# A change to a kernel

A Trainium2 kernel in Tile. Each change is traced through the code before it is run; then its result is given, and at the end why.

## The inputs

From the reference program:

~~~python
D_MODEL = 2048
BATCH = 1
SEQ = 256
DEPTH = 2
N_MIXERS = 2
CONV_WIDTH = 31
SSM_GROUP = 16
SSM_GROUPS = D_MODEL // SSM_GROUP
SSM_STATE = 64
D_FF = 4 * D_MODEL
N_CONV_LAYERS = (DEPTH + 1) // 2
N_SSM_LAYERS = DEPTH // 2
EPS = 1e-6
DT_MIN = 1e-3
DT_MAX = 1e-1
kernel_name = "interleaved_conformer_conv_s5_hybrid"
_drawn_inputs = setup_inputs
def setup_inputs(seed: int = 0) -> dict:
    key = jax.random.key(seed)
    ks = jax.random.split(key, 24)
    f32 = jnp.float32
    D, NC, NS, G, P, C = D_MODEL, N_CONV_LAYERS, N_SSM_LAYERS, SSM_GROUPS, SSM_STATE, SSM_GROUP
    def nrm(k, shape, scale):
        return jax.random.normal(k, shape, f32) * scale
    x = jax.random.normal(ks[0], (BATCH, SEQ, D), f32)
    mix_norm = 1.0 + nrm(ks[1], (DEPTH, D), 0.02)
    conv_w_in = nrm(ks[2], (NC, D, 2 * D), D ** -0.5)
    conv_b_in = nrm(ks[3], (NC, 2 * D), 0.02)
    conv_dw = nrm(ks[4], (NC, CONV_WIDTH, D), CONV_WIDTH ** -0.5)
    conv_dw_b = nrm(ks[5], (NC, D), 0.02)
    conv_ln_g = 1.0 + nrm(ks[6], (NC, D), 0.02)
    conv_ln_b = nrm(ks[7], (NC, D), 0.02)
    conv_w_out = nrm(ks[8], (NC, D, D), D ** -0.5)
    conv_b_out = nrm(ks[9], (NC, D), 0.02)
    ssm_lambda_re = -0.5 + nrm(ks[10], (NS, G, P), 0.01)
    ssm_lambda_im = (math.pi * jnp.arange(P, dtype=f32))[None, None, :] + nrm(ks[11], (NS, G, P), 0.01)
    ssm_log_dt = jax.random.uniform(ks[12], (NS, G), f32, math.log(DT_MIN), math.log(DT_MAX))
    ssm_b_re = nrm(ks[13], (NS, G, P, C), (2 * C) ** -0.5)
    ssm_b_im = nrm(ks[14], (NS, G, P, C), (2 * C) ** -0.5)
    ssm_c_re = nrm(ks[15], (NS, G, C, P), P ** -0.5)
    ssm_c_im = nrm(ks[16], (NS, G, C, P), P ** -0.5)
    ssm_d = 1.0 + nrm(ks[17], (NS, D), 0.1)
    ssm_w_glu = nrm(ks[18], (NS, D, 2 * D), D ** -0.5)
    mlp_norm = 1.0 + nrm(ks[19], (DEPTH, D), 0.02)
    mlp_w_up = nrm(ks[20], (DEPTH, D, D_FF), D ** -0.5)
    mlp_w_down = nrm(ks[21], (DEPTH, D_FF, D), D_FF ** -0.5)
    final_norm = 1.0 + nrm(ks[22], (D,), 0.02)
    return {"x": x, "mix_norm": mix_norm,
            "conv_w_in": conv_w_in, "conv_b_in": conv_b_in, "conv_dw": conv_dw,
            "conv_dw_b": conv_dw_b, "conv_ln_g": conv_ln_g, "conv_ln_b": conv_ln_b,
            "conv_w_out": conv_w_out, "conv_b_out": conv_b_out,
            "ssm_lambda_re": ssm_lambda_re, "ssm_lambda_im": ssm_lambda_im,
            "ssm_log_dt": ssm_log_dt, "ssm_b_re": ssm_b_re, "ssm_b_im": ssm_b_im,
            "ssm_c_re": ssm_c_re, "ssm_c_im": ssm_c_im, "ssm_d": ssm_d,
            "ssm_w_glu": ssm_w_glu, "mlp_norm": mlp_norm, "mlp_w_up": mlp_w_up,
            "mlp_w_down": mlp_w_down, "final_norm": final_norm}
def setup_inputs(seed=0):
    import zlib
    import numpy as np
    out = dict(_drawn_inputs(seed))
    spreads = {}
    factors = {'mix_norm': 3.939,
     'conv_b_in': 4.318,
     'conv_ln_g': 3.927,
     'conv_ln_b': 4.791,
     'conv_b_out': 2.819,
     'ssm_lambda_re': 200.0,
     'ssm_log_dt': 24.584,
     'ssm_b_re': 28.112,
     'ssm_b_im': 29.056,
     'ssm_c_re': 27.32,
     'ssm_c_im': 28.224,
     'final_norm': 22.314,
     'conv_dw_b': 5.63,
     'mlp_norm': 4.579,
     'ssm_lambda_im': 8.0,
     'ssm_d': 6.454}
    for name, (base, spread) in spreads.items():
        noise = np.random.default_rng([zlib.crc32(name.encode()), seed]).standard_normal(out[name].shape)
        drawn = base * np.exp(spread * noise) if base else spread * noise
        out[name] = __import__('jax').numpy.asarray(drawn.astype(out[name].dtype))
    for name, factor in factors.items():
        out[name] = (out[name] * factor).astype(out[name].dtype)
    return out
~~~

## The kernel

This version passes the check below. Parts that the changes do not touch are left out, as marked.

~~~python
from contextlib import ExitStack, nullcontext
import math
import concourse.bass as bass
import concourse.tile as tile
from concourse import mybir
from concourse.masks import make_identity
from concourse._compat import with_exitstack
F32 = mybir.dt.float32
F32R = mybir.dt.float32r
AF = mybir.ActivationFunctionType
ALU = mybir.AluOpType
AX = mybir.AxisListType.X
PSUM = bass.MemoryType.PSUM
DRAM = bass.MemoryType.DRAM
P = 128
EPS = 1e-6
D = 2048
T = 256
KB = D // P
NB = T // P
NS = D // 512
TAPS = 31
PAD = TAPS - 1
G, ST, GC = 128, 64, 16
CH = 8
VW = PAD + T + 2
NQ = 4
EARLY = 4
PACKED = (12, 13, 14, 15)
URGENT = 300
class Trunk:
    def __init__(self, ctx, tc, a, out):
        self.tc, self.nc, self.a = tc, tc.nc, a
        self.out = out[0].rearrange("(b p) c -> p b c", p=P)
        self.DF = a["mlp_w_up"].shape[2]
        pool = lambda name, bufs, **k: ctx.enter_context(tc.tile_pool(name=name, bufs=bufs, **k))
        self.const = pool("const", 1)
        self.w = pool("w", 3)
        self.blk = pool("blk", 6)
        self.tmp = pool("tmp", 4)
        self.small = pool("small", 2)
        self.acc = pool("acc", 2, space=PSUM)
        self.ms = pool("ms", 4, space=PSUM)
        self.dram = pool("dram", 1, space=DRAM)
        self.steps = []
        self.pending = []
        self.bg = []
        self.rate = self.credit = 0
        self.raws, self.parts = {}, {}
# ... lines 50 to 55 stand in the diff
        return self.tmp.tile(shape, F32, tag="t4", name=name)
    def t2(self, shape, name="t2"):
        return self.tmp.tile(shape, F32, tag="t2", name=name, bufs=3)
    def bank(self, shape, name="bank"):
        return self.ms.tile(shape, F32, tag="ms", name=name)
    def acc2(self, name="acc"):
        return self.acc.tile([P, 2, 512], F32, tag="acc", name=name)
    def add(self, view, shape, consume, pre=None):
        self.steps.append((view, shape, consume, pre))
    def add_f(self, w2d, k0, c0, consume, pre=None):
        self.add(w2d[k0 * P:(k0 + 8) * P, c0:c0 + 256].rearrange("(k p) n -> p k n", p=P), [P, 8, 256], consume, pre)
    def add_t(self, w2d, k0, c0, consume, pre=None):
        self.add(w2d[k0 * P:(k0 + 4) * P, c0:c0 + 512].rearrange("(k p) n -> p k n", p=P), [P, 4, 512], consume, pre)
    def fetch(self, out, in_):
        with self.behind(self.fetched) if self.fetched is not None else nullcontext():
# ... lines 71 to 76 stand in the diff
        nk = shape[1] // 2
        k = slice(0, shape[1]) if half is None else slice(half * nk, half * nk + nk)
        if len(shape) == 4:
            for j in range(shape[2]):
                self.fetch(raw[:, k, j, :], view[:, k, j, :])
        else:
            self.fetch(raw[:, k], view[:, k])
        self.loaded = i + 1
    def split(self, h, urgent=True):
        i, half = divmod(h, 2)
        raw = self.raws[i] if half == 0 else self.raws.pop(i)
        nk = raw.shape[1] // 2
        sl = raw[:, half * nk:(half + 1) * nk]
        hi = self.w.tile([P, nk] + list(raw.shape[2:]), F32R, tag="hi", name="hi", bufs=4)
        lo = self.w.tile([P, nk] + list(raw.shape[2:]), F32R, tag="lo", name="lo", bufs=4)
        with self.tc.high_priority(offset=URGENT if urgent else 0):
            self.nc.scalar.activation(hi, sl, AF.Copy)
            eng = self.nc.gpsimd if i in self.pool_lo else self.nc.vector
            ins = eng.tensor_tensor(out=lo, in0=sl, in1=hi.bitcast(F32), op=ALU.subtract)
            if i in self.pool_lo:
                self.pool_ins = ins
        self.parts[h] = (hi, lo)
    def after(self, n, fn):
        self.pending.append([n, fn])
    def tick(self):
        for e in self.pending:
            e[0] -= 1
        due = [e for e in self.pending if e[0] <= 0]
        self.pending = [e for e in self.pending if e[0] > 0]
        for e in due:
            e[1]()
    def pop_bg(self, budget):
        self.credit += budget
        while self.credit > 0 and self.bg:
            c, fn = self.bg.pop(0)
            fn()
            self.credit -= c
        if not self.bg:
            self.credit = 0
    def flush(self):
        self.pop_bg(1e9)
        self.credit = 0
    def run_steps(self):
        n = 2 * len(self.steps)
        ns = 0
        for h in range(n):
            i, half = divmod(h, 2)
            _, _, consume, pre = self.steps[i]
            entering = i == self.barrier and half == 0
            if entering:
                pre()
                self.barrier = pre = None
            while self.loaded < min(len(self.steps), i + 4):
                self.load(self.loaded)
            if entering:
                with ExitStack() as es:
                    for ins in self.split_after:
                        es.enter_context(self.behind(ins))
                    while ns < h + 4:
                        self.split(ns, False)
                        ns += 1
            while ns < min(n, h + 4, n if self.barrier is None else 2 * self.barrier):
                self.split(ns)
                ns += 1
            if half == 0 and pre is not None:
                pre()
            hi, lo = self.parts.pop(h)
            consume(hi, lo, half)
            self.tick()
            self.pop_bg(self.rate)
        while self.pending:
            self.tick()
    def keep_warm(self, n, after):
        ps = self.bank([P, P], name="warm")
        with self.behind(after):
            for _ in range(n):
                self.nc.tensor.matmul(ps, lhsT=self.ident, rhs=self.ident, start=True, stop=True)
    def mm_f(self, accs, xT, hi, lo, k0, first, last):
        mm = self.nc.tensor.matmul
        for kk in range(4):
# ... lines 157 to 242 left out
    def setup(self):
        nc, a, const = self.nc, self.a, self.const
        m0 = self.small.tile([KB, P], F32, tag="dg", name="m0")
        nc.scalar.dma_start(out=m0, in_=a["mix_norm"][0].rearrange("(k p) -> k p", p=P))
# ... lines 247 to 260 left out
        nc.tensor.transpose(ps, m0, self.ident[0:KB, 0:KB])
# ... lines 262 to 301 left out
    def packed_taps(self):
        nc = self.nc
        n = len(PACKED)
        self.R = self.blk_tile([P, 3, 4, T + 28], name="R")
# ... lines 306 to 314 left out
        def block(dp, i):
            with self.behind(self.pool_ins):
# ... lines 317 to 320 left out
    def behind(self, ins):
        return self.tc.issue_after(getattr(ins, "ins", ins))
# ... lines 323 to 325 left out
    def conv_in(self):
# ... lines 327 to 331 left out
        for c in range(KB):
            for kc in range(2):
# ... lines 334 to 342 left out
                if c >= 2:
                    self.pool_lo.add(len(self.steps))
# ... lines 345 to 355 left out
        with self.tc.high_priority(offset=URGENT):
# ... lines 357 to 364 left out
    def depthwise_packed(self, c):
        nc = self.nc
        i = PACKED.index(c)
        R = self.R[:, i % 3]
        last = c == KB - 1
        if last:
            for r in range(4):
                for g in range(4):
                    o = R[32 * r:32 * r + 32, g, :]
# ... lines 374 to 379 left out
            self.warm = nc.scalar.activation(warm, R[:, 0, 0:1], AF.Silu)
        else:
            vd = self.dram.tile([P, VW], F32, name=f"vd{i}")
            nc.scalar.dma_start(out=vd, in_=self.vb(c))
            def fetch():
                for r in range(4):
                    nc.scalar.dma_start(out=R[32 * r:32 * r + 32],
                                        in_=vd.rearrange("(g c) t -> c g t", g=4)[:, :, r:r + T + 28])
            self.after(1, fetch)
        def products(ps, q0, q1):
            for q in range(q0, q1):
                for g in range(4):
                    nc.tensor.matmul(ps[32 * g:32 * g + 32, :], lhsT=self.wpk[:, i, 8 * g + q, :],
                                     rhs=R[:, g, 4 * q:4 * q + T], start=q == 0, stop=q == 7, skip_group_check=True)
# ... lines 394 to 450 left out
        if not all(i in self.fed for i in g):
# ... lines 452 to 470 left out
    def centre(self, c, n):
# ... lines 472 to 474 left out
        sq = self.t4([P, n, T], name="sq")
# ... lines 476 to 492 left out
    def ln_finish(self):
# ... lines 494 to 499 left out
        with self.tc.high_priority(offset=URGENT):
# ... lines 501 to 504 left out
        with self.behind(ins):
# ... lines 506 to 520 left out
        with self.behind(self.dg):
            centred(2)
            centred(4)
        for k0 in range(0, KB, 2):
            if k0 % 8 == 0:
                self.sT.append(self.blk_tile([P, 8, 2, T], F32R, name="sT"))
            for k, n in ((0, 1), (1, 1)) if k0 == 0 else ((k0, 2),):
                z = self.t2([P, n, T], name="z")
                ins = nc.vector.tensor_tensor(out=z, in0=self.cblks(k, n), in1=r[:, 0:1, :].broadcast_to([P, n, T]),
# ... lines 530 to 535 left out
            if k0 + 6 < KB:
                with self.behind(ins):
                    centred(k0 + 6)
    def conv_out(self):
# ... lines 540 to 552 left out
        for n in range(NS):
            for kc in range(4):
# ... lines 555 to 568 left out
                if n == 0 and kc < 2:
                    self.pool_lo.add(len(self.steps))
# ... lines 571 to 582 left out
    def mlp(self, layer, last_slice, hooks=None):
# ... lines 584 to 605 left out
        def down(s):
            for n in range(NS):
                by_block = layer == 1 and s == nsl - 1 and n == NS - 1
                for kc in range(2):
# ... lines 610 to 619 left out
                    def consume_by_block(hi, lo, half, kc=kc):
# ... lines 621 to 627 left out
                        def part(h, i):
                            with self.behind(self.mm_last):
# ... lines 630 to 644 left out
                    self.add_t(w_dn, s * 8 + kc * 4, n * 512, consume_by_block if by_block else consume,
                               (hooks or {}).get((nsl - 1 - s, n, kc)))
# ... lines 647 to 697 left out
    def ssm_prep(self):
# ... lines 699 to 702 left out
        self.Kd = self.dram.tile([G, GC, 15 * GC], F32, name="Kd")
        self.Vd = self.dram.tile([P, G, P], F32, name="Vd")
        self.Bd = self.dram.tile([G, 2, ST, GC], F32, name="Bd")
# ... lines 706 to 709 left out
        def loads():
            s["b"] = self.blk_tile([P, 4, ST * GC], name="bb")
# ... lines 712 to 717 left out
            s["g"] = self.tmp.tile([P, GC], F32, tag="g1", name="g1", bufs=1)
            nc.scalar.dma_start(out=s["g"], in_=a["mix_norm"][1].rearrange("(g c) -> g c", c=GC))
            z = self.t2([P, 512], name="zero")
            nc.vector.memset(z, 0.0)
            for h in range(4):
                dma(out=self.Kd[:, 4 * h:4 * h + 4, 0:7 * GC],
                    in_=z[:, 0:4 * 7 * GC].rearrange("g (c e) -> g c e", c=4))
            i3 = self.ident.rearrange("p (j t) -> p j t", t=CH)
            dtau = self.small.tile([P, CH], F32, tag="dtau", name="dtau", bufs=1)
            nc.vector.tensor_reduce(out=dtau, in_=i3.rearrange("p j t -> p t j"), axis=AX, op=ALU.add)
            self.rowsel = const.tile([P, CH, GC], F32, name="rowsel")
            nc.vector.tensor_copy(out=self.rowsel, in_=dtau[:, ::-1].unsqueeze(2).broadcast_to([P, CH, GC]))
# ... lines 730 to 733 left out
            nc.scalar.dma_start(out=dg[:, 1, 0:GC], in_=a["ssm_d"][0].rearrange("(g c) -> g c", c=GC))
            self.tt(dg[:, 0, 0:GC], dg[:, 1, 0:GC], s["g"], ALU.mult)
# ... lines 736 to 741 left out
        def anchored():
            with self.behind(self.pool_ins), self.behind(self.warm):
                loads()
        add(2, anchored)
        def base():
# ... lines 747 to 753 left out
            pw = s["pw"] = self.t4([P, 2, CH, ST], name="pw")
# ... lines 755 to 804 left out
            for d in range(1, CH):
# ... lines 806 to 808 left out
        def gains():
            b = s["b"].rearrange("g i (p c) -> g i p c", c=GC)
            gb = s["g"].unsqueeze(1).broadcast_to([P, ST, GC])
            kb = [s["k"][:, i, :].unsqueeze(2).broadcast_to([P, ST, GC]) for i in range(2)]
            t = self.t4([P, ST, GC], name="gt")
# ... lines 814 to 818 left out
        def wstage(d):
            if d == 0:
                s["ws"] = self.blk_tile([P, 2, GC, 2, ST], name="ws")
            ws = s["ws"][:, d % 2]
            b = s["b"].rearrange("g i (p c) -> g i c p", c=GC)
# ... lines 824 to 826 left out
            else:
                pw = [s["pw"][:, i, d - 1, :].unsqueeze(1).broadcast_to([P, GC, ST]) for i in range(2)]
                t = self.t4([P, GC, ST], name="wt")
                self.cmul(ws[:, :, 0, :], ws[:, :, 1, :], (b[:, 0], b[:, 1]), pw, t, self.ptt)
            dma(out=self.Wd[d * GC:(d + 1) * GC].rearrange("c g x -> g c x"), in_=ws.rearrange("g c i p -> g c (i p)"))
        for d in range(CH):
# ... lines 833 to 844 left out
        def turn(B):
            R = self.t4([P, 2, 16, 32], name="R")
            nc.gpsimd.memset(R[:, 0, :, 0], 1.0)
            nc.gpsimd.memset(R[:, 1, :, 0], 0.0)
            nc.gpsimd.tensor_copy(out=R[:, :, :, 1], in_=s["u"][:, :, 16 * B:16 * B + 16])
            t = self.t2([P, 16, 16], name="rt")
            for k in (1, 2, 4, 8, 16):
                n = min(k, 31 - k)
                lo = [R[:, i, :, 1:n + 1] for i in range(2)]
                by = [R[:, i, :, k:k + 1].broadcast_to([P, 16, n]) for i in range(2)]
                self.cmul(R[:, 0, :, k + 1:k + n + 1], R[:, 1, :, k + 1:k + n + 1], lo, by, t[:, :, 0:n], self.ptt)
            dma(out=self.Rd[:, B], in_=R.rearrange("p i g j -> p (i g j)"))
        for B in range(NQ):
            add(14, lambda B=B: turn(B))
        def powers():
            pw = s["pw"]
            pr, pi = s["pr"], s["pi"] = [self.t4([P, G, CH], name="pv") for _ in range(2)]
# ... lines 862 to 867 left out
            for d in range(1, CH):
# ... lines 869 to 871 left out
        def cload():
# ... lines 873 to 878 left out
            s["c12"] = self.blk_tile([P, 2, G, GC], name="c12")
# ... lines 880 to 890 left out
        def bload():
            s["bv"] = self.blk_tile([P, 2, 2048], name="bv")
            s["b"] = s["bv"][:, 0, :]
            for h in range(0, G, 32):
                dma(out=s["b"][:, h * GC:(h + 32) * GC].rearrange("p (g c) -> p g c", c=GC),
                    in_=self.Bd[h:h + 32].rearrange("g i p c -> (i p) g c"))
        add(6, bload)
        def vstage(k):
            vs = s["bv"][:, 1, 0:1152].rearrange("p (g d c) -> p g d c", d=9, c=GC)
            g = slice(8 * k, 8 * k + 8)
            c = [s["c12"][:, i, g, :].unsqueeze(2).broadcast_to([P, 8, 8, GC]) for i in range(2)]
            p = [s[x][:, g, :].unsqueeze(3).broadcast_to([P, 8, 8, GC]) for x in ("pr", "pi")]
            t = self.t4([P, 8, 8, GC], name="vt")
# ... lines 904 to 909 left out
        def kstage(k):
            vs = s["bv"][:, 1, 0:1152].rearrange("p (g x) -> p g x", x=9 * GC)
            bs = s["bv"].rearrange("p i x -> p (i x)")
            ps = self.bank([P, 2, P], name="kp")
            for gl in range(8):
                q, hh = gl % 4, gl // 4
                nc.tensor.matmul(ps[32 * q:32 * q + 32, hh, :], lhsT=bs[:, (8 * k + gl) * GC:(8 * k + gl + 2) * GC],
# ... lines 917 to 919 left out
            for j in range(2):
                self.stt(ks[:, j, 0:GC], self.m32[:, 0:GC], self.dgl[:, k, j:j + 1], ks[:, j, 0:GC], ALU.mult, ALU.add)
            kd = self.Kd.rearrange("(k h q) c e -> k q c h e", k=16, h=2, q=4)
            for q in range(NQ):
                dma(out=kd[k, q, :, :, 7 * GC:15 * GC], in_=ks[32 * q:32 * q + GC])
# ... lines 925 to 929 left out
    def ssm_slice(self, n):
        nc = self.nc
        if n == 0:
            self.ssq = self.new_ssq()
            self.chunks = []
            self.xJ = self.blk_tile([P, NQ, CH, P], name="xJ")
        self.sumsq(self.ssq, n, n == NS - 1)
        s = slice(n * 512, (n + 1) * 512)
        xsv = self.xs.rearrange("(b p) c -> p b c", p=P)
        nc.scalar.dma_start(out=xsv[:, :, s], in_=self.x[:, :, s])
        rows = self.xs.rearrange("(j t) c -> j t c", t=CH)
        for q in range(NQ):
            c0 = n * 512 + q * P
            self.xj = nc.gpsimd.dma_start(out=self.xJ[32 * q:32 * q + 32, n], in_=rows[:, :, c0:c0 + P])
        def chunks(late=None):
            xr = self.t4([P, 8, CH, GC], name="xr")
            o, x = xr.rearrange("p g t c -> p t g c")[:, ::-1], self.xJ[:, n].rearrange("p t (g c) -> p t g c", c=GC)
            if n < 2:
                nc.gpsimd.tensor_copy(out=o, in_=x)
            else:
                nc.scalar.activation(o, x, AF.Copy)
            if late is not None:
                late.append(lambda: transposes(xr))
            else:
                transposes(xr)
        def transposes(xr):
            for g in range(0, 8, 4):
                ps = self.bank([P, 4, P], name="ut")
                for gg in range(4):
                    nc.tensor.transpose(ps[:, gg, :], xr[:, g + gg].rearrange("p t c -> p (t c)"), self.ident)
                nc.scalar.activation(self.xJ[:, n, g:g + 4, :], ps, AF.Copy)
        self.chunks.append(chunks)
        if n < 2:
            self.after(4, chunks)
    def table(self, kind, B):
        if kind == "R":
            t = self.t4([P, 2, 16, 32], name="R")
            self.fetch(t.rearrange("p i g j -> p (i g j)"), self.Rd[:, B])
        else:
            t = self.blk_tile([P, 32, P], name=kind + "t")
        if kind in "WV":
            src = self.Wd if kind == "W" else self.Vd
            for h in range(0, 32, 16):
                self.fetch(t[:, h:h + 16, :], src[:, 32 * B + h:32 * B + h + 16, :])
        elif kind == "M":
            base = self.Kd[32 * B:32 * B + 32]
            for d in range(CH):
                self.fetch(t[d * GC:(d + 1) * GC], base[:, :, d * GC:d * GC + P].rearrange("g c x -> c g x"))
        self.tables[kind, B] = t
    def ssm_start(self):
        nc = self.nc
        r = self.rstd_tok(self.ssq)
        rs = self.small.tile([P, NB, 16], F32, tag="rs", name="rs", bufs=1)
        for b in range(NB):
            self.ts(rs[:, b], self.selj, r[:, b:b + 1], ALU.mult)
        ps = self.bank([P, 32], name="rj")
        self.keep_warm(18, self.mm_last)
        self.rj = nc.tensor.matmul(ps, lhsT=self.rowsel.rearrange("p t c -> p (t c)"),
                                   rhs=rs.rearrange("p b j -> p (b j)"), start=True, stop=True)
        self.rJ = self.small.tile([P, 32], F32, tag="rJ", name="rJ", bufs=1)
        self.scaled = nc.vector.tensor_copy(out=self.rJ, in_=ps)
        warm = self.small.tile([P, 1], F32, tag="ld", name="ld")
        with self.behind(self.sq):
            self.warm = nc.scalar.activation(warm, self.ones[:, 0:1], AF.Gelu_apprx_tanh)
        self.S = self.blk_tile([P, 4, 2, 16, 32], name="S")
        for i in range(2):
            nc.gpsimd.memset(self.S[:, i, :, :, 0], 0.0)
        self.X = {}
    def ssm_scale(self, B):
        with self.behind(self.scaled):
            for g in range(0, 8, 4):
                u = self.xJ[:, B, g:g + 4, :].rearrange("p g (q j) -> p (g q) j", j=32)
                self.scaled = self.nc.vector.tensor_tensor(out=u, in0=u, in1=self.rJ.unsqueeze(1).broadcast_to([P, 16, 32]),
                                                           op=ALU.mult)
    def ssm_front(self, B):
        nc = self.nc
        U = self.xJ[:, B]
        W = self.tables.pop(("W", B))
        X = self.t4([P, 2, 8, ST], name="X")
        for g in range(8):
            if g % 4 == 0:
                A = self.bank([P, 4, 2, ST], name="xw")
            for q in range(NQ):
                nc.tensor.matmul(A[32 * q:32 * q + 32, g % 4], lhsT=U[:, g, 32 * q:32 * q + 32],
# ... lines 1014 to 1019 stand in the diff
                self.xtr = nc.tensor.transpose(ps[i][:, g].rearrange("p q j -> p (q j)"),
                                    X[:, i, 2 * g:2 * g + 2, :].rearrange("p g x -> p (g x)"), self.ident)
        self.X[B] = ps
    def ssm_scan(self, B):
        nc = self.nc
        ps, R = self.X.pop(B), self.tables.pop(("R", B))
        S, t = self.S[:, B % 2], self.S[:, 2:4]
        m = self.t2([P, 16, 32], name="m")
        with self.behind(self.xj if B else self.pow_ins):
            nc.gpsimd.tensor_copy(out=m, in_=self.m8[:, 16 * B:16 * B + 16].unsqueeze(2).broadcast_to([P, 16, 32]))
            self.m0 = nc.gpsimd.memset(m[:, :, 0], 0.0)
        ps = [p.rearrange("p g q j -> p q g j")[:, :, :, 0:31] for p in ps]
        re = lambda x: x.rearrange("p (q g) j -> p q g j", q=NQ)[:, :, :, 1:32]
        c, s = re(R[:, 0]), re(R[:, 1])
        t1, t2 = re(t[:, 0, 0]), re(t[:, 1, 0])
        self.tt(re(S[:, 0]), c, ps[0], ALU.mult)
        self.tt(t1, s, ps[1], ALU.mult)
        self.tt(re(S[:, 1]), c, ps[1], ALU.mult)
        self.tt(t2, s, ps[0], ALU.mult)
        self.tt(re(S[:, 0]), re(S[:, 0]), t1, ALU.add)
        self.tt(re(S[:, 1]), re(S[:, 1]), t2, ALU.subtract)
        flat = lambda x: x.rearrange("p g j -> p (g j)")
        for i in range(2):
            nc.vector.tensor_tensor_scan(out=flat(S[:, i]), data0=flat(m), data1=flat(S[:, i]), initial=0.0,
                                         op0=ALU.mult, op1=ALU.add)
        b = lambda i: R[:, i].unsqueeze(1).broadcast_to([P, 2, 16, 32])
        self.tt(t[:, 0], b(0), S, ALU.mult)
        self.tt(t[:, 1], b(1), S, ALU.mult)
        SS = self.t4([P, 16, 2, 32], name="SS")
        for h in range(2):
            r = slice(64 * h, 64 * h + 64)
            self.tt(SS[0:64, :, h, :], t[r, 0, 0], t[r, 1, 1], ALU.subtract)
            self.scaled = nc.vector.tensor_tensor(out=SS[64:128, :, h, :], in0=t[r, 0, 1], in1=t[r, 1, 0], op=ALU.add)
        return SS
    def ssm_local(self, B):
        nc = self.nc
        M = self.tables.pop(("M", B))
        if B < 2:
            A = self.acc2()
            A = self.mv[B] = [A[:, h].rearrange("p (g t c) -> p g t c", g=4, c=GC) for h in range(2)]
        else:
            A = self.mv[B] = [self.bank([P, 4, CH, GC], name="mv") for _ in range(2)]
        U = self.xJ[:, B]
        for g in range(8):
            for q in range(NQ):
                self.mmm = nc.tensor.matmul(A[g // 4][32 * q:32 * q + 32, g % 4], lhsT=U[:, g, 32 * q:32 * q + 32],
                                 rhs=M[:, 8 * q + g, :], start=g % 4 == 0, stop=False, skip_group_check=True)
    def ssm_back(self, B):
        nc = self.nc
# ... lines 1069 to 1081 stand in the diff
            self.yT.append(self.blk_tile([P, 8, 2, T], F32R, name="yT"))
        Y = [self.bank([P, 4, P], name="yt") for _ in range(2)]
        for t in range(CH):
            self.yt = nc.tensor.transpose(Y[t // 4][:, t % 4], y[:, t].rearrange("p g c -> p (g c)"), self.ident)
        k = (B % 2) * 4
        for hh in range(2):
            src = Y[hh].rearrange("p t (q j) -> p q j t", q=NQ)
            hi, lo = (self.yT[-1][:, k:k + 4, i, :].rearrange("p q (j t) -> p q j t", t=CH)[:, :, :, 4 * hh:4 * hh + 4]
                      for i in range(2))
            self.yhi = self.hsplit(src, hi, lo)
    def glu(self):
        w = self.a["ssm_w_glu"][0]
        st = {}
        self.yT = []
        get = self.table
        def begin():
            self.mv = {}
            self.ssm_start()
            with self.behind(self.warm):
                self.chunks[2]()
            for B in range(3):
# ... lines 1103 to 1143 stand in the diff
                for h in (1, 0):
                    def consume(hi, lo, half, n=n, B=B, h=h):
                        if B == 0 and half == 0:
                            st[h] = self.acc2()
                            if n == 0 and h == 1:
                                st["ssq"] = self.new_ssq()
                        k0 = (B % 2) * 4 + half * 2
                        self.mm_t(st[h], lambda kk: self.yT[B // 2][:, k0 + kk], hi, lo,
                                  B == 0 and half == 0, B == NQ - 1 and half == 1)
                        if B == NQ - 1 and half == 1 and h == 1:
                            st["g"] = self.t4([P, NB, 512], name="sg")
                            self.nc.scalar.activation(st["g"], st[1], AF.Sigmoid)
                        if B == NQ - 1 and half == 1 and h == 0:
                            if n == 0:
                                self.new_hT()
                            self.glu_out(n, st[0], st["g"])
                            self.feed(n, st["ssq"], "mlp1")
                    pre = None
                    if n == 0:
                        self.pool_lo.add(len(self.steps))
                    if n == 0 and h == 1:
                        pre = begin if B == 0 else (lambda B=B: more(B))
                    self.add_t(w, B * 4, h * D + n * 512, consume, pre)
    def glu_out(self, n, val, g):
        s = self.x[:, :, n * 512:(n + 1) * 512]
        self.tt(g, val, g, ALU.mult)
        self.tt(s, s, g, ALU.add)
    def final_slice(self, n):
        nc = self.nc
        if n == 0:
            self.ssq = self.small.tile([P, NB, NS + 1], F32, tag="ssqF", name="ssqF", bufs=1)
            self.gF = self.blk_tile([P, D], name="gF")
            nc.gpsimd.dma_start(out=self.gF, in_=self.a["final_norm"].unsqueeze(0).broadcast_to([P, D]))
        s = slice(n * 512, (n + 1) * 512)
        self.sumsq(self.ssq, n)
        self.tt(self.x[:, :, s], self.x[:, :, s], self.gF[:, s].unsqueeze(1).broadcast_to([P, NB, 512]), ALU.mult)
    def final_add(self, b, i, c, acc):
        xc = self.x[:, b, D - 512 + c.start:D - 512 + c.stop]
        self.tt(xc, xc, acc, ALU.add)
        junk = self.t2([P, c.stop - c.start], name="junk")
        ssq = self.ssq[:, b, NS - 1 + i:NS + i]
        if i == 0:
            self.nc.scalar.activation(junk, xc, AF.Square, accum_out=ssq)
        else:
            self.nc.vector.scalar_tensor_tensor(out=junk, in0=xc, scalar=1.0, in1=xc, op0=ALU.mult, op1=ALU.mult,
                                                accum_out=ssq)
    def final_block(self, b):
        nc = self.nc
        n = NS - 1 + b
        s0 = self.small.tile([P, 1], F32, tag="ssa", name="ssa")
        nc.vector.tensor_reduce(out=s0, in_=self.ssq[:, b, 0:n], axis=AX, op=ALU.add)
        self.ts(s0, s0, 1.0 / D, ALU.mult, EPS, ALU.add)
        ss = self.small.tile([P, 1], F32, tag="ssb", name="ssb")
        ins = self.stt(ss, self.ssq[:, b, n:n + 1], 1.0 / D, s0, ALU.mult, ALU.add)
        r = self.small.tile([P, 1], F32, tag="rb", name="rb")
        nc.gpsimd.tensor_tensor(out=r, in0=ss, in1=self.mhalf[:, 0:1], op=ALU.pow)
        xc = self.x[:, b, D - 512:]
        with self.behind(ins):
            self.tt(xc, xc, self.gF[:, D - 512:], ALU.mult)
        for n in range(NS):
            s = slice(n * 512, (n + 1) * 512)
            xc = self.x[:, b, s]
            if n % 2:
                nc.scalar.activation(xc, xc, AF.Copy, scale=r)
            else:
                self.ts(xc, xc, r, ALU.mult)
            nc.sync.dma_start(out=self.out[:, b, s], in_=xc)
    def store_x(self, n):
        s = slice(n * 512, (n + 1) * 512)
        self.nc.sync.dma_start(out=self.out[:, :, s], in_=self.x[:, :, s])
    def build(self, stop=None):
        store = lambda n, *_: self.store_x(n)
        self.pool_lo = set()
        self.rate = 8
        self.conv_in()
        self.conv_out()
        self.setup()
        self.packed_taps()
        if stop == "conv":
            self.feed = store
# ... lines 1224 to 1230 left out
        def first():
            self.end_prep()
            self.table("W", 0)
        get = lambda *k: lambda: self.table(*k)
        self.mlp(0, self.ssm_slice, {(1, 0, 1): first, (1, 1, 1): get("W", 1), (1, 2, 1): get("M", 0), (0, 0, 0): get("V", 0),
                                     (0, 2, 0): get("R", 0), (0, 3, 0): get("R", 1)})
# ... lines 1237 to 1246 left out
def kernel(**inputs):
# ... lines 1248 to 1252 left out
    for name, value in inputs.items():
        a = np.ascontiguousarray(value)
        arrays[f"in_{name}_dram"] = a
        aps[name] = nc.dram_tensor(f"in_{name}_dram", a.shape, mybir.dt.from_np(a.dtype), kind="ExternalInput").ap()
    out = nc.dram_tensor("out_0_dram", _OUT[0], mybir.dt.from_np(np.dtype(_OUT[1])), kind="ExternalOutput").ap()
# ... lines 1258 to 1261 left out
~~~

## The check

Each version is built for the chip and then run in the instruction-level simulator with its race detector on. The run must end, and the outputs must be finite and agree with the reference within bounds. A version can fail by a data race, a semaphore race, a deadlock, NaN or inf, wrong values, a read of memory that it has not written, or a refusal by the build. The simulator fills memory that was never written with NaN and refuses most reads of bytes that still belong to an earlier tile. Tile gives a tile its slot at its first write; tiles of one tag take their slots in the order in which the code first writes them, while other ready work may be reordered; a deadlock over slots is found when the kernel is built. The race detector takes semaphore waits and drains, with what follows from them, as order. Queue order serves between TensorE's matmuls and transposes, except in the row-tile case below; on another engine it does not order a compute instruction's write after an earlier compute instruction's read, whatever the distance. It also counts as data races, when nothing orders them, two engines on one PSUM bank and 32-partition quadrant, reads included; two matmuls from different row tiles of one tiling mode into one bank and quadrant; and two Pool instructions in which different Q7 cores both read or both write the same 16 partitions, the cores being counted from each operand's start partition. A wait on an engine's compute instruction covers its earlier compute instructions. Most reads of SBUF or PSUM bytes last written under another tensor's name are refused, padding included.

## Change 1, to the kernel above

~~~diff
--- before.py
+++ after.py
@@ -50,6 +50,7 @@
         self.loaded = 0
         self.fetched = None
         self.barrier = None
+        self.before_load = {}
     def blk_tile(self, shape, dt=F32, name="blk"):
         return self.blk.tile(shape, dt, tag="blk", name=name)
     def t4(self, shape, name="t4"):
@@ -71,6 +72,8 @@
             self.fetched = self.nc.sync.dma_start(out=out, in_=in_)
     def load(self, i, half=None):
         view, shape, _, _ = self.steps[i]
+        for kind in self.before_load.pop(i, ()):
+            self.table(*kind)
         if not half:
             self.raws[i] = self.w.tile(shape, F32, tag="raw", name="raw", bufs=3)
         raw = self.raws[i]
@@ -1014,6 +1017,10 @@
                                  rhs=W[:, 8 * q + g, :], start=g % 4 == 0, stop=g % 4 == 3, skip_group_check=True)
             if g % 4 == 3:
                 self.xev = nc.scalar.activation(X[:, :, g - 3:g + 1, :].rearrange("p i g x -> p g i x"), A, AF.Copy)
+        self.X[B] = X
+    def ssm_turn(self, B):
+        nc = self.nc
+        X = self.X[B]
         ps = [self.bank([P, 4, NQ, 32], name="xtr") for _ in range(2)]
         for i in range(2):
             for g in range(4):
@@ -1069,13 +1076,13 @@
         SS = self.ssm_scan(B)
         V = self.tables.pop(("V", B))
         A = self.mv.pop(B)
-        y = self.t4([P, CH, 8, GC], name="y")
         if B == 0:
-            self.keep_warm(18, self.mmm)
+            self.keep_warm(9, self.mmm)
         for g in range(8):
             for q in range(NQ):
                 self.vmm = nc.tensor.matmul(A[g // 4][32 * q:32 * q + 32, g % 4], lhsT=SS[:, 4 * q + g // 2, g % 2, :],
                                  rhs=V[:, 8 * q + g, :], start=False, stop=g % 4 == 3, skip_group_check=True)
+        y = self.t4([P, CH, 8, GC], name="y")
         for g in (0, 4):
             nc.scalar.activation(y[:, :, g:g + 4, :].rearrange("p t g c -> p g t c"), A[g // 4], AF.Gelu_apprx_tanh)
         if B % 2 == 0:
@@ -1103,41 +1110,40 @@
                 self.ssm_scale(B)
             self.ssm_front(0)
             get("W", 2)
+            self.ssm_turn(0)
+            self.ssm_front(1)
             get("M", 1)
-            self.ssm_front(1)
+            self.ssm_turn(1)
             with self.behind(self.xtr):
                 self.ssm_local(0)
+            get("V", 1)
             xev, late = self.xev, []
             with self.behind(xev):
                 self.chunks[3](late)
+            with self.behind(self.mmm):
+                self.ssm_front(2)
             self.ssm_back(0)
+            get("R", 2)
+            get("W", 3)
+            self.turned = self.scaled
+            self.split_after = (xev, self.turned, self.m0)
+            with self.behind(self.vmm):
+                self.ssm_turn(2)
             with self.behind(self.vmm), self.behind(self.yhi):
                 late[0]()
-            self.turned = self.scaled
-            self.split_after = (xev, self.turned, self.m0)
-            get("V", 1)
-            with self.behind(self.yt):
-                self.ssm_front(2)
-            get("W", 3)
             with self.behind(self.yt):
                 self.ssm_local(1)
-            get("M", 2)
-            get("R", 2)
             self.ssm_back(1)
-            get("V", 2)
         def more(B):
             if B == 1:
                 self.ssm_scale(3)
                 self.ssm_front(3)
+                self.ssm_turn(3)
             if B < 3:
                 self.ssm_local(B + 1)
-            if B == 1:
-                get("M", 3)
-                get("R", 3)
-            if B < 3:
                 self.ssm_back(B + 1)
-            if B == 1:
-                get("V", 3)
+        self.before_load = {len(self.steps) + i: t for i, t in ((4, (("M", 2), ("V", 2))), (5, (("R", 3),)),
+                                                                (6, (("M", 3), ("V", 3))))}
         self.barrier = len(self.steps)
         for n in range(NS):
             for B in range(NQ):
~~~

### Trace

1. The diff, hunk by hunk:
   - `__init__` gains `self.before_load = {}`.
   - `load` pops that dict at step `i` and calls `self.table(*kind)` first. This touches tags `blk` and `t4` and the sync DMA queue.
   - `ssm_front` ends after evacuating `X` and stores `self.X[B] = X`. The new `ssm_turn` takes it back and does the transposes into two `ms` banks `xtr`.
   - `ssm_back`: the `y` tile call moves below the `vmm` matmuls, and `keep_warm` goes from 18 to 9.
   - `begin`: `front(2)` moves ahead of `back(0)`, `ssm_turn(2)` comes after it, and `late[0]()` follows that. V1, R2 and W3 are fetched at other points; M2 and V2 leave.
   - `more`: M3, R3 and V3 leave, and `ssm_turn(3)` is added.
   - `before_load` is filled with M2, V2 at +4, R3 at +5, and M3, V3 at +6.

2. Is each table in `self.tables` before its pop? The loop order is B, then h in (1, 0), so the barrier step b is B0h1, b+2 is B1h1 and b+4 is B2h1. `run_steps` keeps `loaded` up to `i + 4`. At i=b+1 it loads b+4, so M2 and V2 come first. At i=b+2 it loads b+5, so R3 comes before `pre`, because `load` precedes `pre()` for a non-barrier step. `more(1)` then pops W3, M2, R2 and V2, all present. At i=b+3 it loads b+6, giving M3 and V3. At i=b+4 `more(2)` pops M3, R3 and V3. `more(3)` skips everything by `B < 3`. Keys are absolute because `len(self.steps)` is taken in `glu` just before `self.barrier`. No KeyError arises.

3. Does `ssm_turn` see the right objects? `self.X[B]` holds the SBUF `X` until the turn. The context after the new function is the old tail, which ends `self.X[B] = ps`, so `ssm_scan` pops the PSUM pair. Each of the turns 0, 1, 2 and 3 runs once, before its scan. `nc` is defined in the new function. Closed.

4. `ms` has 4 slots. First writes in order: xw0 (2, released in turn), xtr0 (2), xw1 (2), xtr1 (2). Now xtr0 and xtr1 hold all four. `front(2)` asks for xw2 while the only releases are the reads of `ps` in `ssm_scan(0)`, which stands later in the code. Is that a cycle? The four multiplies of scan 0 need R0 and `S`, and write `S` only. They need no `ms` tile, and they precede SS0. They are ready work on VectorE, so xtr0 is released and xw2 gets its banks. `local(0)` uses `acc2`, not `ms`. No cycle at this point.

5. Onwards in `ms`: the warm bank takes a slot after an xw2 bank is evacuated by ACT, and is free after its matmuls. Y0 takes two beside xtr1 and is freed by `hsplit`. `ssm_turn(2)` then takes xtr2, so xtr1 and xtr2 hold four. `late[0]()` needs a `ut` bank, released only by `ssm_scan(1)`, later in the code. Scan 1's multiplies need R1, xtr1 and `S[:, 1]`. The scratch `S[:, 2:4]` was last read by scan 0's final subtract and add. None needs xr3 or `ut`, so they run, xtr1 goes free, and `ut` proceeds. Y1 follows.

6. `more(1)`: xw3 uses the two free banks, then xtr3 makes four with xtr2. `local(2)` wants two `mv` banks, which scan 2 frees by its multiplies; R2 is loaded, so this resolves. Y2 waits for the Gelu reads of `mv`. In `more(2)`, mv3 follows Y2's release, then scan 3 frees xtr3. Closed.

7. `t4` has 4 slots. Order: R0, xr1, R1, xr2, X0, X1, xr3, X2, SS0, y0, R2, SS1, y1, R3, X3 and so on.
   - At X2 the live ones are R0, R1 and xr3, so X2 is the fourth; its write needs xw2, which step 4 opens.
   - SS0 must then find a slot while X2 waits for turn 2, xr3 for late, and R1 for scan 1. Only R0 can go. Its last readers are the two products `self.tt(t[:, i], b(i), S, ...)`, written before SS0's first write. So SS0 takes R0's slot.
   - y0's first write is the Gelu, after all `vmm` reads of SS0, so SS0's slot is free by then.
   - R2 takes y0's slot after the `yt` transposes, or X2's after turn 2.
   - SS1 finds X2's slot, and y1 one of R1, SS1 or xr3.

   No cycle.

8. Is SS0 over R0 a race, VectorE reading then writing the same bytes? The slot comes by a release that depends on all accessors, and Tile emits the waits; the writes also follow `t`, which is computed from those reads. It closes on Tile's release, not on queue order.

9. `blk` has 6 slots, each of 16 KiB tiles. Before `begin` ends its first part: xJ, W0, W1, M0, V0, S.
   - W2 takes W0's after `front(0)`, M1 takes W1's after `front(1)`, and V1 takes M0's after `local(0)`.
   - yT0 takes W2's after `front(2)`, and W3 takes V0's after `vmm` of B=0. Live: xJ, S, M1, V1, yT0, W3.
   - M2 and V2 take M1's and V1's after `local(1)` and `back(1)`.
   - In `more(1)` W3 goes after `front(3)`, so yT1 has a slot. M3 and V3 then take those of M2 and V2. Live: six.

   It fits exactly at each point.

10. Can the sync queue block itself? Its order is W2, M1, V1, R2, W3, raw b+3, M2, V2, raw b+4, R3, raw b+5, M3, V3, raw b+6. Each table waits only on compute fed by tables fetched earlier. V2 waits for `vmm` of B=1, which needs V1, R1 and M1, none behind it. Raw b+3 needs a raw slot freed by splits of loaded steps. Those splits are behind `(xev, self.turned, self.m0)`; `xev` is `front(1)`'s local value, and the other two are scan 0's, as the old assignment took them. No cycle.

11. Do the `behind` edges point backwards? `mmm` is `local(0)`'s last matmul before `front(2)`; `vmm` and `yhi` belong to `back(0)` before `late`; `yt` belongs to `back(0)` before `local(1)`. In `keep_warm(9, self.mmm)` `mmm` is still `local(0)`'s. All go from later to earlier instructions.

12. Data order on xJ: `chunks[3]` reads `xJ[:, 3]` into xr3, late's ACT copies write it back, and `ssm_scale(3)` and `front(3)` come after in `more(1)`. `front(2)` reads `xJ[:, 2]` after its scale in `begin`. The program order is right, so values stay the same. PSUM: the Trainium skill's PSUM page makes two engines on one bank and quadrant a collision; `xw`, `xtr`, `ut` and `Y` are separate tiles of whole banks, and within one tile Tile waits between PE and ACT or DVE. Halving the warm matmuls changes no value, since nothing reads that bank.

13. Weighing: no new operand form appears, and no table is read before its load. The riskiest access is xw2's first write, with all four `ms` banks held by xtr0 and xtr1. It is closed by scan 0's four `self.tt(..., ps[...])` reads, which need nothing behind it. SS0 over R0 is second, closed by the products before it. The left-out `hsplit` and `new_hT` lines do not change these counts. The forecast is a pass.

Verdict before the run: it passes the check (chance of passing: 86 in 100).

### Result

The version passed the check.

## Why change 1 passed

A near version deadlocked:

~~~text
DeadlockException: Deadlock detected!
Tile hi_10300 (needed by I-10302, InstActivation from kernel.py::96) is waiting for a slot of tag 'hi' (without tag= or offset=, a tile's tag is its name) of pool 'w' (bufs=4); all of that tag's slots are held by hi_10270, hi_10274, hi_10278, hi_10282.
Tile SS_10081 (needed by I-10082, InstTensorTensor from kernel.py::667) is waiting for a slot of tag 't4' of pool 'tmp' (bufs=4); all of that tag's slots are held by R_10021, R_9761, X_10028, xr_10026.
If the tiles on a line above must be live at the same time, raise bufs= for their tag or give some of them another tag.
[cut]
~~~

From that version to this one:

~~~diff
--- before.py
+++ after.py
@@ -1077,5 +1077,4 @@
         V = self.tables.pop(("V", B))
         A = self.mv.pop(B)
-        y = self.t4([P, CH, 8, GC], name="y")
         if B == 0:
             self.keep_warm(9, self.mmm)
@@ -1084,4 +1083,5 @@
                 self.vmm = nc.tensor.matmul(A[g // 4][32 * q:32 * q + 32, g % 4], lhsT=SS[:, 4 * q + g // 2, g % 2, :],
                                  rhs=V[:, 8 * q + g, :], start=False, stop=g % 4 == 3, skip_group_check=True)
+        y = self.t4([P, CH, 8, GC], name="y")
         for g in (0, 4):
             nc.scalar.activation(y[:, :, g:g + 4, :].rearrange("p t g c -> p g t c"), A[g // 4], AF.Gelu_apprx_tanh)
@@ -1117,5 +1117,4 @@
             with self.behind(self.xtr):
                 self.ssm_local(0)
-            get("R", 2)
             get("V", 1)
             xev, late = self.xev, []
@@ -1124,6 +1123,7 @@
             with self.behind(self.mmm):
                 self.ssm_front(2)
+            self.ssm_back(0)
+            get("R", 2)
             get("W", 3)
-            self.ssm_back(0)
             self.turned = self.scaled
             self.split_after = (xev, self.turned, self.m0)
~~~

The tightest place is tag `t4`, four slots, at SS0's first write. In the passing order the first writes run R0, xr1, R1, xr2, X0, X1, xr3, X2, SS0, y0, R2. When SS0 asks, R1, xr3 and X2 are live. R1 waits for scan 1. xr3's transposes, `late[0]()`, stand under `self.vmm` and `self.yhi`. X2 waits for `ssm_turn(2)`, placed under `self.vmm`. All of those need SS0. R0's last reads are scan 0's two `b(i)` products, written before SS0, so one slot opens.

What keeps it so is `get("R", 2)` standing after `self.ssm_back(0)`. The near version fetched R2 before `chunks[3]` and `front(2)`. Its message lists `R_10021, R_9761, X_10028, xr_10026` as holders while `SS_10081` waits: likely R2, R1, X2 and xr3. R2 had used up the spare slot, so X2 took R0's, and nothing was left that could be freed without SS0. The waiting `hi_10300` is likely a consequence, the weight halves being unable to be consumed.

The rule, slots given at first write in code order within a tag, comes from the check's statement; the message confirms the count of four. Moving the `y` call past the matmuls changes no first write under that rule. The move of W3 concerns tag `blk`, which the printed part of the message does not name.

The trace in hindsight. The forecast was right. Step 7 decided it: it counted "R0, R1 and xr3, so X2 is the fourth" and gave SS0 the slot of R0, leaving R2 until after y0. That is the same tag and the same waiting tile as in the near version's message. The pass settles the doubts over `ms` (steps 4 to 6), `blk` (step 9) and the sync queue (step 10) as far as the build and simulator go; chip behaviour was not run. Step 13 ranked the `ms` wait for xw2 above the `t4` wait for SS0, though `t4` is where the near version broke. The closing remark on `hsplit` and `new_hT` rested on left-out lines.

To carry over. When a table fetch or a stage moves earlier in a Tile kernel, list the first writes of its tag in code order and, at each one, ask whether some current holder can be released without the tile that is waiting. A prefetch placed ahead of that tile can use up the only spare slot.
